# Hybrid conv and HGRN2 layer with two SwiGLU FFNs and gated embedding

A Trainium2 kernel in Tile, and a series of changes to it. Each change is traced through the code, then its result is given.

The kernel builds a list of `Unit` objects, each a matmul of up to 512 columns for both 128-row tiles, and walks their contraction pairs in order. Weights arrive by DMA into `raw` slots and are split by ScalarE and VectorE into float32r high and low parts `wh` and `wl`; TensorE adds three products into a PSUM bank of `ps_a`, and a unit's `epi` evacuates it. Work that follows an epilogue is queued with `defer` and traced after a given number of `tick()` calls, or sooner if `need`, `settle` or `drain` pops it, and the recurrent mixer `hgrn` is a generator advanced one step per tick. Five region pools (`ffn1`, `hgrn`, `merge`, `ffn2`, `ple`) are opened in turn over the same SBUF bytes. Tile derives the semaphores from the traced order and gives each tile a slot of its tag at its first write.

## The reference

~~~python
import jax, jax.numpy as jnp
from jax import lax
import numpy as np
D_MODEL = 2048
BATCH = 1
SEQ = 256
DEPTH = 1
PLE_DIM = 256
CONV_WIDTH = D_MODEL // 2
CONV_K = 3
HG_DK = 128
HG_DV = 128
HG_HEADS = (D_MODEL // 2) // HG_DV
CHUNK = 32
D_FF = ((8 * D_MODEL // 3 + 127) // 128) * 128
LN_EPS = 1e-5
RMS_EPS = 1e-6
ALPHA = (2.0 * DEPTH) ** 0.25
BETA = (8.0 * DEPTH) ** -0.25
MIX_SIZES = (CONV_WIDTH,) * 3 + (HG_HEADS * HG_DK,) * 2 + (HG_HEADS * HG_DV,) * 2 + (D_MODEL,) * 2
MIX_COLS = sum(MIX_SIZES)
kernel_name = "hybrid_conv_hgrn2_macaron_deepnorm"
def _split_points():
    return [int(s) for s in np.cumsum(MIX_SIZES)[:-1]]
def layer_norm(x, g, b):
    xf = x.astype(jnp.float32)
    mu = xf.mean(-1, keepdims=True)
    var = jnp.square(xf - mu).mean(-1, keepdims=True)
    y = (xf - mu) * lax.rsqrt(var + LN_EPS) * g.astype(jnp.float32) + b.astype(jnp.float32)
    return y.astype(x.dtype)
def swiglu(x, w_in, w_out):
    a, u = jnp.split(x @ w_in, 2, axis=-1)
    return (jax.nn.silu(a) * u) @ w_out
def causal_dwconv(u, w):
    return lax.conv_general_dilated(
        u, w[:, None, :].astype(u.dtype), window_strides=(1,), padding=[(CONV_K - 1, 0)],
        dimension_numbers=("NWC", "WIO", "NWC"), feature_group_count=u.shape[-1])
def short_conv_mixer(b_gate, c_gate, h, w_conv):
    return b_gate * causal_dwconv(c_gate * h, w_conv)
def chunked_gla(q, k, v, logf):
    bsz, s, h, dk = q.shape
    dv = v.shape[-1]
    n = s // CHUNK
    def to_chunks(t):
        return t.reshape(bsz, n, CHUNK, h, t.shape[-1]).transpose(1, 0, 3, 2, 4)
    qc, kc, vc, gc = to_chunks(q), to_chunks(k), to_chunks(v), to_chunks(logf)
    causal = jnp.tril(jnp.ones((CHUNK, CHUNK), dtype=bool))[:, :, None]
    def step(state, inp):
        qb, kb, vb, gb = inp
        cum = jnp.cumsum(gb, axis=2)
        o_inter = jnp.einsum('bhck,bhkv->bhcv', qb * jnp.exp(cum), state)
        diff = cum[:, :, :, None, :] - cum[:, :, None, :, :]
        decay = jnp.exp(jnp.where(causal, diff, -jnp.inf))
        scores = jnp.einsum('bhtk,bhsk,bhtsk->bhts', qb, kb, decay)
        o_intra = jnp.einsum('bhts,bhsv->bhtv', scores, vb)
        last = cum[:, :, -1:, :]
        new_state = (jnp.exp(last[:, :, 0, :])[..., None] * state
                     + jnp.einsum('bhsk,bhsv->bhkv', kb * jnp.exp(last - cum), vb))
        return new_state, o_inter + o_intra
    s0 = jnp.zeros((bsz, h, dk, dv), jnp.float32)
    _, o = lax.scan(step, s0, (qc, kc, vc, gc))
    return o.transpose(1, 0, 3, 2, 4).reshape(bsz, s, h, dv)
def hgrn2_mixer(q_raw, f_raw, i_in, g_raw, lower_bound, norm_w):
    bsz, s, _ = q_raw.shape
    f32 = jnp.float32
    q = jax.nn.silu(q_raw.astype(f32)).reshape(bsz, s, HG_HEADS, HG_DK)
    lb = lower_bound.reshape(HG_HEADS, HG_DK)
    f = lb + (1.0 - lb) * jax.nn.sigmoid(f_raw.astype(f32)).reshape(bsz, s, HG_HEADS, HG_DK)
    k = 1.0 - f
    v = i_in.astype(f32).reshape(bsz, s, HG_HEADS, HG_DV)
    o = chunked_gla(q, k, v, jnp.log(f))
    o = o * lax.rsqrt(jnp.mean(jnp.square(o), -1, keepdims=True) + RMS_EPS) * norm_w.astype(f32)
    o = o * jax.nn.silu(g_raw.astype(f32).reshape(bsz, s, HG_HEADS, HG_DV))
    return o.reshape(bsz, s, HG_HEADS * HG_DV).astype(q_raw.dtype)
def setup_inputs(seed: int = 0) -> dict:
    key = jax.random.key(seed)
    ks = jax.random.split(key, 18)
    nrm = lambda k, shape, scale: jax.random.normal(k, shape, jnp.float32) * scale
    L = DEPTH
    return {
        "x": nrm(ks[0], (BATCH, SEQ, D_MODEL), 1.0),
        "p": nrm(ks[1], (L, BATCH, SEQ, PLE_DIM), 1.0),
        "ln_g": 1.0 + nrm(ks[2], (L, 4, D_MODEL), 0.02),
        "ln_b": nrm(ks[3], (L, 4, D_MODEL), 0.02),
        "ffn1_w_in": nrm(ks[4], (L, D_MODEL, 2 * D_FF), D_MODEL ** -0.5),
        "ffn1_w_out": nrm(ks[5], (L, D_FF, D_MODEL), BETA * D_FF ** -0.5),
        "mix_w_in": nrm(ks[6], (L, D_MODEL, MIX_COLS), D_MODEL ** -0.5),
        "conv_w": nrm(ks[7], (L, CONV_K, CONV_WIDTH), CONV_K ** -0.5),
        "hg_lower_bound": nrm(ks[8], (L + 1, HG_HEADS * HG_DK), 0.1),
        "hg_norm_w": 1.0 + nrm(ks[9], (L, HG_DV), 0.02),
        "branch_w_conv": nrm(ks[10], (L, CONV_WIDTH, D_MODEL), BETA * CONV_WIDTH ** -0.5),
        "branch_w_hgrn": nrm(ks[11], (L, HG_HEADS * HG_DV, D_MODEL), BETA * (HG_HEADS * HG_DV) ** -0.5),
        "mix_w_out": nrm(ks[12], (L, D_MODEL, D_MODEL), BETA * D_MODEL ** -0.5),
        "ffn2_w_in": nrm(ks[13], (L, D_MODEL, 2 * D_FF), D_MODEL ** -0.5),
        "ffn2_w_out": nrm(ks[14], (L, D_FF, D_MODEL), BETA * D_FF ** -0.5),
        "ple_w_gate": nrm(ks[15], (L, D_MODEL, D_MODEL), D_MODEL ** -0.5),
        "ple_w_proj": nrm(ks[16], (L, PLE_DIM, D_MODEL), BETA * PLE_DIM ** -0.5),
    }
def reference(x, p, ln_g, ln_b, ffn1_w_in, ffn1_w_out, mix_w_in, conv_w, hg_lower_bound,
              hg_norm_w, branch_w_conv, branch_w_hgrn, mix_w_out, ffn2_w_in, ffn2_w_out,
              ple_w_gate, ple_w_proj):
    lower_bounds = jnp.cumsum(jax.nn.softmax(hg_lower_bound.astype(jnp.float32), axis=0), axis=0)
    splits = _split_points()
    for i in range(DEPTH):
        x = layer_norm(ALPHA * x + 0.5 * swiglu(x, ffn1_w_in[i], ffn1_w_out[i]), ln_g[i, 0], ln_b[i, 0])
        z = x @ mix_w_in[i]
        b_gate, c_gate, h_conv, q_raw, f_raw, i_in, g_raw, gate_conv, gate_hgrn = jnp.split(z, splits, axis=-1)
        y_conv = short_conv_mixer(b_gate, c_gate, h_conv, conv_w[i])
        y_hgrn = hgrn2_mixer(q_raw, f_raw, i_in, g_raw, lower_bounds[i], hg_norm_w[i])
        merged = (jax.nn.sigmoid(gate_conv) * (y_conv @ branch_w_conv[i])
                  + jax.nn.sigmoid(gate_hgrn) * (y_hgrn @ branch_w_hgrn[i]))
        x = layer_norm(ALPHA * x + merged @ mix_w_out[i], ln_g[i, 1], ln_b[i, 1])
        x = layer_norm(ALPHA * x + 0.5 * swiglu(x, ffn2_w_in[i], ffn2_w_out[i]), ln_g[i, 2], ln_b[i, 2])
        ple = jax.nn.sigmoid(x @ ple_w_gate[i]) * (p[i] @ ple_w_proj[i])
        x = layer_norm(ALPHA * x + ple, ln_g[i, 3], ln_b[i, 3])
    return x
_drawn_inputs = setup_inputs
def setup_inputs(seed=0):
    import zlib
    import numpy as np
    out = dict(_drawn_inputs(seed))
    spreads = {}
    factors = {'hg_lower_bound': 8.0, 'hg_norm_w': 8.0}
    for name, (base, spread) in spreads.items():
        noise = np.random.default_rng([zlib.crc32(name.encode()), seed]).standard_normal(out[name].shape)
        drawn = base * np.exp(spread * noise) if base else spread * noise
        out[name] = __import__('jax').numpy.asarray(drawn.astype(out[name].dtype))
    for name, factor in factors.items():
        out[name] = (out[name] * factor).astype(out[name].dtype)
    return out
~~~

## The kernel

This version passes the check below.

~~~python
from bisect import insort
from collections import deque
from contextlib import ExitStack, nullcontext
import concourse.bass as bass
import concourse.tile as tile
from concourse import mybir
from concourse._compat import with_exitstack
from concourse.masks import make_identity
F32 = mybir.dt.float32
F32R = mybir.dt.float32r
I32 = mybir.dt.int32
AF = mybir.ActivationFunctionType
ALU = mybir.AluOpType
PSUM = bass.MemoryType.PSUM
P = 128
D = 2048
S = 256
NT = 2
DFF = 5504
CW = 1024
CC = 512
KG = 2
NRAW = 4
NMAIN = 6
SPLIT = (8, 8)
EARLY = (4, 4, 8)
LATE = (4, 12)
LONG = (12, 4)
EXTRA = {"ffn1": 4, "hgrn": 0, "merge": 0, "ffn2": 3, "ple": 1}
ALPHA = 2.0 ** 0.25
LN_EPS = 1e-5
RMS_EPS = 1e-6
class Stat:
    def __init__(self):
        self.parts = {}
    def get(self, t, k):
        h, l = self.parts[t, k // 4]
        return h[:, k % 4, :], l[:, k % 4, :]
class Unit:
    def __init__(self, stat, w, row, nk, col, width, epi, split=SPLIT):
        self.stat, self.w, self.row, self.nk = stat, w, row, nk
        self.col, self.width, self.epi = col, width, epi
        self.blocks = []
        k = 0
        for n in split:
            end = min(nk, k + n)
            if k < end:
                self.blocks.append([list(range(i, min(end, i + KG))) for i in range(k, end, KG)])
            k = end
@with_exitstack
def hybrid_layer(ctx: ExitStack, tc: tile.TileContext, x, p, ln_g, ln_b, ffn1_w_in, ffn1_w_out, mix_w_in,
                 conv_w, hg_lower_bound, hg_norm_w, branch_w_conv, branch_w_hgrn, mix_w_out,
                 ffn2_w_in, ffn2_w_out, ple_w_gate, ple_w_proj, out):
    nc = tc.nc
    def pool(name, bufs=1, **kw):
        return ctx.enter_context(tc.tile_pool(name=name, bufs=bufs, **kw))
    const = pool("const")
    res = pool("res")
    wp = pool("wp")
    op = pool("op")
    st = pool("st")
    region = {}
    def open_region(kind):
        if "ctx" in region:
            region.pop("ctx").close()
        region["ctx"] = ExitStack()
        region["kind"] = kind
        region["pool"] = region["ctx"].enter_context(tc.tile_pool(name=kind, bufs=1, reuse_waits="tile"))
    def rtile(shape, dtype=F32, **kw):
        return region["pool"].tile(shape, dtype, **kw)
    ps_a = pool("ps_a", 4, space=PSUM)
    ps_t = pool("ps_t", 2, space=PSUM)
    ps_h = pool("ps_h", 2, space=PSUM)
    state = {"tick": 0}
    later = []
    unsettled = set()
    gate = {}
    background = deque()
    def defer(delay, fn):
        insort(later, (state["tick"] + delay, fn), key=lambda e: e[0])
    def step_background():
        while background:
            try:
                next(background[0])
                return True
            except StopIteration:
                background.popleft()
        return False
    def tick():
        state["tick"] += 1
        while later and later[0][0] <= state["tick"]:
            later.pop(0)[1]()
        step_background()
    def drain():
        while later or background:
            if later:
                later.pop(0)[1]()
            else:
                step_background()
    def need(stat, t, k):
        while (t, k // 4) not in stat.parts:
            if later:
                later.pop(0)[1]()
            elif not step_background():
                raise AssertionError("operand never made")
        return stat.get(t, k)
    def gated(part):
        ins, n = gate.get(part, (None, 0))
        gate[part] = (ins, n - 1)
        return tc.issue_after(ins) if n > 0 else nullcontext()
    def settle(c):
        while c in unsettled:
            later.pop(0)[1]()
    ident = const.tile([P, P], F32, name="ident")
    make_identity(nc, ident)
    ones = const.tile([P, 1], F32, name="ones")
    nc.gpsimd.memset(ones, 1.0)
    xt = [res.tile([P, D], F32, tag=f"x{t}", name=f"x{t}") for t in range(NT)]
    xin = x[0].rearrange("(t p) d -> t p d", p=P)
    gbT = const.tile([P, 96], F32, name="gbT")
    rows = const.tile([40, P], F32, name="rows")
    normw = const.tile([P, P], F32, name="normw")
    def load_x(t, c):
        nc.sync.dma_start(xt[t][:, c * CC : (c + 1) * CC], xin[t][:, c * CC : (c + 1) * CC])
    masks = {}
    for b in (1, 2, 4, 8, 16, 32, 64):
        n = 64 // b
        m = const.tile([P, n, b], F32, tag=f"mask{b}", name=f"mask{b}")
        nc.gpsimd.memset(m, 1.0)
        nc.gpsimd.affine_select(out=m, in_=m, compare_op=ALU.is_ge, fill=0.0, base=0,
                                pattern=[[-2 * b, n], [0, b]], channel_multiplier=1)
        nc.gpsimd.affine_select(out=m, in_=m, compare_op=ALU.is_ge, fill=0.0, base=b - 1,
                                pattern=[[2 * b, n], [0, b]], channel_multiplier=-1)
        masks[b] = m
    def transposed(src, nb):
        tp = ps_t.tile([P, CC], F32, tag="tp", name="tp")
        for i in range(nb):
            state["turned"] = nc.tensor.transpose(tp[:, i * P : (i + 1) * P], src[:, i * P : (i + 1) * P], ident).ins
        return tp
    def halves(stat, t, g, src, nb, tag):
        where, bufs = (region["pool"], 4) if tag == "m" else (op, 8)
        h = where.tile([P, 4, P], F32R, tag=tag + "h", name=tag + "h", bufs=bufs)
        l = where.tile([P, 4, P], F32R, tag=tag + "l", name=tag + "l", bufs=bufs)
        hf = h[:, :nb, :].rearrange("p a b -> p (a b)")
        lf = l[:, :nb, :].rearrange("p a b -> p (a b)")
        nc.scalar.copy(hf, src)
        nc.vector.tensor_tensor(out=lf, in0=src, in1=hf.bitcast(F32), op=ALU.subtract)
        stat.parts[t, g] = (h, l)
    def to_stat(stat, t, g, src, nb, tag):
        tp = transposed(src, nb)
        halves(stat, t, g, tp[:, : nb * P], nb, tag)
    def turn_blocks(dst, src, nb):
        cols = src[:, : nb * P].rearrange("p (a b c) -> p a b c", b=4, c=32)
        for q in range(4):
            for b in range(4):
                nc.vector.transpose(dst[32 * b : 32 * b + 32, :nb, 32 * q : 32 * q + 32], cols[32 * q : 32 * q + 32, :, b, :])
    def to_stat_blocks(stat, t, g, src, nb, tag):
        y = rtile([P, 4, P], F32, tag="hT", name="hT", bufs=2)
        turn_blocks(y, src, nb)
        halves(stat, t, g, y[:, :nb, :].rearrange("p a b -> p (a b)"), nb, tag)
    stats = {}
    def ln_stat(t, c):
        if c == 0:
            stats[t] = st.tile([P, 4, 6], F32, tag="bn", name="bn", bufs=2)
        nc.vector.bn_stats(stats[t][:, c, :], xt[t][:, c * CC : (c + 1) * CC])
    def rsqrt_of(v, n, mul, add):
        w = st.tile([P, n], F32, tag=f"w{n}", name="w", bufs=4)
        m = st.tile([P, n], F32, tag=f"n{n}", name="m", bufs=4)
        r = st.tile([P, n], F32, tag=f"r{n}", name="r", bufs=4)
        u = st.tile([P, n], F32, tag=f"u{n}", name="u", bufs=4)
        nc.vector.tensor_scalar(out=w, in0=v, scalar1=4.0 * mul, scalar2=4.0 * add, op0=ALU.mult, op1=ALU.add)
        nc.scalar.activation(r, w, AF.Sqrt)
        nc.vector.tensor_scalar(out=m, in0=v, scalar1=-4.0 * mul, scalar2=-4.0 * add, op0=ALU.mult, op1=ALU.add)
        nc.vector.reciprocal(r, r)
        if n == 1:
            nc.vector.scalar_tensor_tensor(out=u, in0=r, scalar=m, in1=r, op0=ALU.mult, op1=ALU.mult)
        else:
            nc.vector.tensor_tensor(out=u, in0=r, in1=r, op=ALU.mult)
            nc.vector.tensor_tensor(out=u, in0=u, in1=m, op=ALU.mult)
        nc.vector.scalar_tensor_tensor(out=r, in0=u, scalar=3.0, in1=r, op0=ALU.add, op1=ALU.mult)
        return r
    def moments(t, scale):
        mv = st.tile([P, 2], F32, tag="mv", name="mv", bufs=2)
        nc.vector.bn_aggr(mv, stats[t])
        return mv[:, 0:1], rsqrt_of(mv[:, 1:2], 1, 1.0, LN_EPS / scale ** 2)
    def affine_rows(i, c, ts):
        gb = wp.tile([P, KG, CC], F32, tag="raw", name="gb", bufs=NRAW)
        for a, src in enumerate((ln_g, ln_b)):
            nc.sync.dma_start(gb[:, a, :], src[0, i : i + 1, c * CC : (c + 1) * CC].broadcast_to([P, CC]))
        def apply():
            for t in ts:
                xc = xt[t][:, c * CC : (c + 1) * CC]
                nc.vector.tensor_tensor(out=xc, in0=xc, in1=gb[:, 0, :], op=ALU.mult)
                nc.vector.tensor_tensor(out=xc, in0=xc, in1=gb[:, 1, :], op=ALU.add)
            unsettled.remove(c)
        defer(4, apply)
    def layer_norm(t, i, scale, stat):
        mean, r = moments(t, scale)
        def operand(c, xc):
            y = st.tile([P, CC], F32, tag="silu", name="y", bufs=2)
            tp = transposed(xc, 4)
            if t == 0 and c < 2:
                gate["pe"] = state["turned"], 1
            for a in range(4):
                k = i * 16 + 4 * c + a
                nc.scalar.activation(y[:, a * P : (a + 1) * P], tp[:, a * P : (a + 1) * P], AF.Identity,
                                     bias=gbT[:, 48 + k : 49 + k], scale=gbT[:, k : k + 1])
            halves(stat, t, c, y, 4, "x")
        for c in range(4):
            xc = xt[t][:, c * CC : (c + 1) * CC]
            norm = nc.vector.tensor_scalar(out=xc, in0=xc, scalar1=mean, scalar2=r, op0=ALU.subtract, op1=ALU.mult)
            defer((6 if t == 0 else 4) + c, lambda c=c, xc=xc: operand(c, xc))
            if c == 1 and t == 0:
                gate["lo"] = norm.ins, 2
        if t == NT - 1:
            for c in range(4):
                unsettled.add(c)
                defer(16 + 6 * c, lambda c=c: affine_rows(i, c, range(NT)))
    def layer_norm_out(t, gb):
        mean, r = moments(t, 1.0)
        for c in range(4):
            xc = xt[t][:, c * CC : (c + 1) * CC]
            nc.vector.scalar_tensor_tensor(out=xc, in0=xc, scalar=mean, in1=gb[c], op0=ALU.subtract, op1=ALU.mult)
            nc.vector.scalar_tensor_tensor(out=xc, in0=xc, scalar=r, in1=gb[4 + c], op0=ALU.mult, op1=ALU.add)
            nc.sync.dma_start(out[0, t * P : (t + 1) * P, c * CC : (c + 1) * CC], xc)
    units = []
    def ffn(xs, w_in, w_out, ln_i, nxt):
        parts = [(0, 16), (16, 16), (32, 11)]
        for pi, (k0, nk) in enumerate(parts):
            g = Stat()
            ff0 = k0 * P
            ncols = nk * P
            for ci, c0 in enumerate(range(0, ncols, CC)):
                w = min(CC, ncols - c0)
                silu = {}
                def epi_a(t, acc, silu=silu, w=w):
                    silu[t] = st.tile([P, CC], F32, tag="silu", name="silu", bufs=2)
                    nc.scalar.activation(silu[t][:, :w], acc, AF.Silu)
                def epi_u(t, acc, silu=silu, w=w, ci=ci, g=g):
                    h = st.tile([P, CC], F32, tag="h", name="h", bufs=3)
                    nc.vector.tensor_tensor(out=h[:, :w], in0=silu[t][:, :w], in1=acc, op=ALU.mult)
                    defer(2, lambda: to_stat_blocks(g, t, ci, h, w // P, "g"))
                units.append(Unit(xs, w_in, 0, 16, ff0 + c0, w, epi_a, split=(LONG if ln_i else EARLY) if pi + ci == 0 else SPLIT))
                units.append(Unit(xs, w_in, 0, 16, DFF + ff0 + c0, w, epi_u))
            for c in range(4):
                def epi_o(t, acc, c=c, pi=pi):
                    settle(c)
                    xc = xt[t][:, c * CC : (c + 1) * CC]
                    if pi == 0:
                        nc.vector.scalar_tensor_tensor(out=xc, in0=xc, scalar=2.0 * ALPHA, in1=acc,
                                                       op0=ALU.mult, op1=ALU.add)
                    else:
                        nc.vector.tensor_tensor(out=xc, in0=xc, in1=acc, op=ALU.add)
                    if pi == 2:
                        ln_stat(t, c)
                        if c == 3:
                            layer_norm(t, ln_i, 0.5, nxt)
                units.append(Unit(g, w_out, ff0, nk, c * CC, CC, epi_o, split=(12,) if (pi == 2 and c == 3) else SPLIT))
    x0, x1, x2, x3 = Stat(), Stat(), Stat(), Stat()
    w1i, w1o = ffn1_w_in[0], ffn1_w_out[0]
    units.append(("ffn1", lambda: None))
    ffn(x0, w1i, w1o, 0, x1)
    wm = mix_w_in[0]
    lb = const.tile([P, 8], F32, name="lb")
    oml = const.tile([P, 8], F32, name="oml")
    cw = const.tile([P, 24], F32, name="cw")
    def small_loads():
        gb = st.tile([96, P], F32, tag="junk", name="gbr", bufs=1)
        nc.sync.dma_start(gb[0:48, :], ln_g[0, 0:3, :].rearrange("i (k c) -> (i k) c", c=P))
        nc.sync.dma_start(gb[48:96, :], ln_b[0, 0:3, :].rearrange("i (k c) -> (i k) c", c=P))
        nc.sync.dma_start(rows[0:16, :], hg_lower_bound.rearrange("r (h d) -> (r h) d", d=P))
        nc.sync.dma_start(rows[16:40, :], conv_w[0].rearrange("k (b c) -> (k b) c", c=P))
        nc.sync.dma_start(normw, hg_norm_w.broadcast_to([P, P]))
        pin = [st.tile([P, CC], F32, tag="h", name="pin", bufs=3) for t in range(NT)]
        for t in range(NT):
            nc.sync.dma_start(pin[t][:, :256], p[0, 0, t * P : (t + 1) * P, :])
        def place():
            tp = ps_t.tile([P, CC], F32, tag="tp", name="tp")
            nc.tensor.transpose(tp[:, :96], gb, ident[:96, :96])
            nc.vector.tensor_copy(gbT, tp[:, :96])
            for t in range(NT):
                tp = transposed(pin[t], 2)
                ph = const.tile([P, 2, P], F32R, tag=f"ph{t}", name="ph")
                pl = const.tile([P, 2, P], F32R, tag=f"pl{t}", name="pl")
                hf = ph.rearrange("p a b -> p (a b)")
                nc.scalar.copy(hf, tp[:, :256])
                nc.vector.tensor_tensor(out=pl.rearrange("p a b -> p (a b)"), in0=tp[:, :256],
                                        in1=hf.bitcast(F32), op=ALU.subtract)
                pst.parts[t, 0] = (ph, pl)
        defer(8, place)
    def small_inputs():
        tp = ps_t.tile([P, CC], F32, tag="tp", name="tp")
        nc.tensor.transpose(tp[:, :40], rows, ident[:40, :40])
        both = const.tile([P, 16], F32, name="both")
        top = const.tile([P, 8], F32, name="top")
        nc.vector.tensor_copy(both, tp[:, :16])
        nc.vector.tensor_copy(cw, tp[:, 16:40])
        nc.vector.tensor_tensor(out=top, in0=both[:, :8], in1=both[:, 8:], op=ALU.max)
        nc.vector.tensor_tensor(out=both[:, :8], in0=both[:, :8], in1=top, op=ALU.subtract)
        nc.vector.tensor_tensor(out=both[:, 8:], in0=both[:, 8:], in1=top, op=ALU.subtract)
        nc.scalar.activation(both, both, AF.Exp)
        nc.vector.tensor_tensor(out=top, in0=both[:, :8], in1=both[:, 8:], op=ALU.add)
        nc.vector.reciprocal(top, top)
        nc.vector.tensor_tensor(out=lb, in0=both[:, :8], in1=top, op=ALU.mult)
        nc.vector.tensor_tensor(out=oml, in0=both[:, 8:], in1=top, op=ALU.mult)
    def hgrn(j, ys, qT, fT, kT, v, sg):
        AT = rtile([P, 4, NT, P], F32, tag="AT", name="AT")
        suf = rtile([P, 4, S], F32, tag="suf", name="suf")
        kb = rtile([P, 4, S], F32, tag="kb", name="kb")
        nc.gpsimd.memset(suf, 1.0)
        nc.vector.tensor_tensor(out=kb, in0=qT, in1=kT, op=ALU.mult)
        yield
        dg = ps_h.tile([P, CC], F32, tag="hg", name="dg")
        for h in range(4):
            for t in range(NT):
                nc.tensor.matmul(dg[:, h * 2 + t : h * 2 + t + 1], kb[:, h, t * P : (t + 1) * P], ones, start=True, stop=True)
        yield
        nc.vector.tensor_tensor(out=AT.rearrange("p h t c -> p (h t) c"),
                                in0=ident.unsqueeze(1).to_broadcast([P, 8, P]),
                                in1=dg[:, :8].unsqueeze(2).to_broadcast([P, 8, P]), op=ALU.mult)
        nc.gpsimd.tensor_copy(kb, kT)
        yield
        for b in (1, 2, 4, 8, 16, 32, 64):
            n = S // (2 * b)
            def lr(a):
                w = a.rearrange("p h (n two b) -> p (h n) two b", two=2, b=b)
                return w[:, :, 0, :], w[:, :, 1, :]
            q_l, q_r = lr(qT)
            k_l, k_r = lr(kT)
            f_l, f_r = lr(fT)
            s_l, s_r = lr(suf)
            qd = rtile([P, 4, NT, 64], F32, tag="qd", name="qd", bufs=2)
            nc.vector.tensor_tensor(out=qd.rearrange("p h t (n b) -> p (h t n) b", b=b), in0=q_r, in1=f_r, op=ALU.mult)
            if b > 1:
                kd_l, kd_r = lr(kb)
                nc.vector.tensor_tensor(out=kd_l, in0=k_l, in1=s_l, op=ALU.mult)
                kd = kb
            else:
                kd = kT
            yield
            gp = ps_h.tile([P, CC], F32, tag="hg", name="gp")
            for h in range(4):
                for t in range(NT):
                    nc.tensor.matmul(gp[:, (h * 2 + t) * 64 : (h * 2 + t + 1) * 64], kd[:, h, t * P : (t + 1) * P],
                                     qd[:, h, t, :], start=True, stop=True)
            tot_r = f_r[:, :, b - 1 : b].to_broadcast([P, 4 * n, b])
            tot_l = f_l[:, :, b - 1 : b].to_broadcast([P, 4 * n, b])
            nc.vector.tensor_tensor(out=s_l, in0=s_l, in1=tot_r, op=ALU.mult)
            yield
            nc.vector.tensor_tensor(out=f_r, in0=f_r, in1=tot_l, op=ALU.mult)
            yield
            a_r = AT.rearrange("p h t (n two b) -> p (h t) n two b", two=2, b=b)[:, :, :, 1, :]
            nc.vector.copy_predicated(
                a_r, masks[b].bitcast(I32).unsqueeze(1).to_broadcast([P, 8, 64 // b, b]),
                gp.rearrange("p (a n b) -> p a n b", a=8, b=b))
            yield
        qd = rtile([P, 4, P], F32, tag="qd", name="qd", bufs=2)
        nc.vector.tensor_tensor(out=qd, in0=qT[:, :, P:], in1=fT[:, :, P:], op=ALU.mult)
        nc.vector.tensor_tensor(out=kb[:, :, :P], in0=kT[:, :, :P], in1=suf[:, :, :P], op=ALU.mult)
        A01 = suf[:, :, :P]
        yield
        gp = ps_h.tile([P, CC], F32, tag="hg", name="gp")
        for h in range(4):
            nc.tensor.matmul(gp[:, h * P : (h + 1) * P], kb[:, h, :P], qd[:, h, :], start=True, stop=True)
        yield
        nc.scalar.copy(A01, gp.rearrange("p (h c) -> p h c", h=4))
        yield
        for t in range(NT):
            po = ps_h.tile([P, CC], F32, tag="hg", name="po")
            for h in range(4):
                c = slice(h * P, (h + 1) * P)
                if t == 0:
                    nc.tensor.matmul(po[:, c], AT[:, h, 0, :], v[0][:, c], start=True, stop=True)
                else:
                    nc.tensor.matmul(po[:, c], A01[:, h, :], v[0][:, c], start=True, stop=False)
                    nc.tensor.matmul(po[:, c], AT[:, h, 1, :], v[1][:, c], start=False, stop=True)
            yield
            ss = st.tile([P, 4], F32, tag="ss", name="ss", bufs=2)
            junk = st.tile([P, P], F32, tag="junk", name="junk", bufs=1)
            for h in range(4):
                nc.scalar.activation(junk, po[:, h * P : (h + 1) * P], AF.Square, accum_out=ss[:, h : h + 1])
            r = rsqrt_of(ss, 4, 1.0 / P, RMS_EPS)
            yield
            y = st.tile([P, CC], F32, tag="h", name="y", bufs=3)
            for h in range(4):
                c = slice(h * P, (h + 1) * P)
                nc.vector.scalar_tensor_tensor(out=y[:, c], in0=po[:, c], scalar=r[:, h : h + 1], in1=sg[t][:, c],
                                               op0=ALU.mult, op1=ALU.mult)
            yield
            yT = rtile([P, 4, P], F32, tag="qd", name="yT", bufs=2)
            turn_blocks(yT, y, 4)
            halves(ys, t, j, yT.rearrange("p a b -> p (a b)"), 4, "g")
            yield
    ya, yb = Stat(), Stat()
    def hgrn_units(j):
        hold = {}
        v, sg = {}, {}
        def epi_f(t, acc):
            if t == 0:
                for n in ("f", "k", "q"):
                    hold[n] = rtile([P, 4, S], F32, tag=n + "T", name=n + "T")
            s = st.tile([P, CC], F32, tag="h", name="s", bufs=3)
            nc.scalar.activation(s, acc, AF.Sigmoid)
            def fn():
                cols = slice(t * P, (t + 1) * P)
                turn_blocks(hold["f"][:, :, cols], s, 4)
                for h in range(4):
                    i = 4 * j + h
                    nc.vector.tensor_scalar(out=hold["f"][:, h, cols], in0=hold["f"][:, h, cols],
                                            scalar1=oml[:, i : i + 1], scalar2=lb[:, i : i + 1],
                                            op0=ALU.mult, op1=ALU.add)
                nc.vector.tensor_scalar(out=hold["k"][:, :, cols], in0=hold["f"][:, :, cols], scalar1=-1.0, scalar2=1.0,
                                        op0=ALU.mult, op1=ALU.add)
            defer(2, fn)
        def epi_q(t, acc):
            s = st.tile([P, CC], F32, tag="h", name="s", bufs=3)
            nc.scalar.activation(s, acc, AF.Silu)
            defer(2, lambda: turn_blocks(hold["q"][:, :, t * P : (t + 1) * P], s, 4))
        def epi_v(t, acc):
            v[t] = rtile([P, CC], F32, tag=f"v{t}", name="v")
            nc.scalar.copy(v[t], acc)
        def epi_g(t, acc):
            sg[t] = rtile([P, CC], F32, tag=f"sg{t}", name="sg")
            nc.scalar.activation(sg[t], acc, AF.Silu)
            sv = sg[t].rearrange("p (h c) -> p h c", h=4)
            nc.vector.tensor_tensor(out=sv, in0=sv, in1=normw.unsqueeze(1).to_broadcast([P, 4, P]), op=ALU.mult)
            if t == 1:
                background.append(hgrn(j, yb, hold["q"], hold["f"], hold["k"], v, sg))
        for base, epi in ((4 * CW, epi_f), (3 * CW, epi_q), (5 * CW, epi_v), (6 * CW, epi_g)):
            units.append(Unit(x1, wm, 0, 16, base + j * CC, CC, epi, split=LONG if j == 0 and epi is epi_f else SPLIT))
    def conv_units(j):
        cst, hold = {}, {}
        def epi_c(t, acc):
            cst[t] = st.tile([P, CC], F32, tag="silu", name="cst", bufs=2)
            nc.scalar.copy(cst[t], acc)
        def epi_h(t, acc):
            if t == 0:
                hold["u"] = rtile([P, 4, S + 2], F32, tag="uT", name="uT")
                hold["c"] = rtile([P, 4, S], F32, tag="cT", name="cT")
                nc.vector.memset(hold["u"][:, :, 0:2], 0.0)
            u = st.tile([P, CC], F32, tag="h", name="u", bufs=3)
            nc.vector.tensor_tensor(out=u, in0=cst[t], in1=acc, op=ALU.mult)
            def fn():
                uT, cT = hold["u"], hold["c"]
                turn_blocks(uT[:, :, 2 + t * P : 2 + (t + 1) * P], u, 4)
                for h in range(4):
                    i = 4 * j + h
                    o = cT[:, h, t * P : (t + 1) * P]
                    nc.vector.tensor_scalar(out=o, in0=uT[:, h, t * P : (t + 1) * P], scalar1=cw[:, i : i + 1],
                                            scalar2=None, op0=ALU.mult)
                    for kk in (1, 2):
                        nc.vector.scalar_tensor_tensor(out=o, in0=uT[:, h, kk + t * P : kk + (t + 1) * P],
                                                       scalar=cw[:, 8 * kk + i : 8 * kk + i + 1], in1=o,
                                                       op0=ALU.mult, op1=ALU.add)
            defer(2, fn)
        def epi_b(t, acc):
            b = st.tile([P, CC], F32, tag="h", name="b", bufs=3)
            nc.scalar.copy(b, acc)
            def fn():
                z = st.tile([P, CC], F32, tag="h", name="z", bufs=3)
                zv = z.rearrange("p (h c) -> p h c", h=4)
                turn_blocks(zv, b, 4)
                nc.vector.tensor_tensor(out=zv, in0=zv, in1=hold["c"][:, :, t * P : (t + 1) * P], op=ALU.mult)
                halves(ya, t, j, z, 4, "g")
            defer(2, fn)
        for base, epi in ((CW, epi_c), (2 * CW, epi_h), (0, epi_b)):
            units.append(Unit(x1, wm, 0, 16, base + j * CC, CC, epi))
    units.append(("hgrn", small_inputs))
    hgrn_units(0)
    conv_units(0)
    hgrn_units(1)
    conv_units(1)
    ms = Stat()
    mc = {}
    def gate_units(c, first):
        sig = {}
        def epi_s(t, acc):
            sig[t] = st.tile([P, CC], F32, tag="silu", name="sig", bufs=2)
            nc.scalar.activation(sig[t], acc, AF.Sigmoid)
        def epi_y(t, acc):
            if first:
                mc[t, c] = rtile([P, CC], tag=f"m{t}{c}", name="m")
                nc.vector.tensor_tensor(out=mc[t, c], in0=sig[t], in1=acc, op=ALU.mult)
            else:
                m = mc[t, c]
                nc.vector.tensor_tensor(out=sig[t], in0=sig[t], in1=acc, op=ALU.mult)
                nc.vector.tensor_tensor(out=m, in0=m, in1=sig[t], op=ALU.add)
                turn = to_stat_blocks if c < 3 else to_stat
                defer(2, lambda: turn(ms, t, c, m, 4, "g" if c < 2 else "m"))
        base = 7 * CW if first else 7 * CW + D
        units.append(Unit(x1, wm, 0, 16, base + c * CC, CC, epi_s))
        units.append(Unit(ya if first else yb, (branch_w_conv if first else branch_w_hgrn)[0], 0, 8, c * CC, CC, epi_y))
    units.append(("merge", drain))
    for c in range(4):
        gate_units(c, True)
    for c in range(4):
        gate_units(c, False)
    for c in range(4):
        def epi_m(t, acc, c=c):
            settle(c)
            xc = xt[t][:, c * CC : (c + 1) * CC]
            nc.vector.scalar_tensor_tensor(out=xc, in0=xc, scalar=ALPHA, in1=acc, op0=ALU.mult, op1=ALU.add)
            ln_stat(t, c)
            if c == 3:
                layer_norm(t, 1, 1.0, x2)
        units.append(Unit(ms, mix_w_out[0], 0, 16, c * CC, CC, epi_m, split=LATE if c == 3 else SPLIT))
    units.append(("ffn2", lambda: None))
    ffn(x2, ffn2_w_in[0], ffn2_w_out[0], 2, x3)
    pst = Stat()
    gb3 = []
    pp = {}
    units.append(("ple", lambda: None))
    for c in range(4):
        def epi_p(t, acc, c=c):
            pp[t, c] = rtile([P, CC], tag=f"p{t}{c}", name="pp")
            nc.scalar.copy(pp[t, c], acc)
        units.append(Unit(pst, ple_w_proj[0], 0, 2, c * CC, CC, epi_p))
    for c in range(4):
        def epi_s(t, acc, c=c):
            settle(c)
            xc = xt[t][:, c * CC : (c + 1) * CC]
            sig = st.tile([P, CC], F32, tag="silu", name="sig", bufs=2)
            nc.scalar.activation(sig, acc, AF.Sigmoid)
            nc.vector.tensor_tensor(out=sig, in0=sig, in1=pp[t, c], op=ALU.mult)
            nc.vector.scalar_tensor_tensor(out=xc, in0=xc, scalar=ALPHA, in1=sig, op0=ALU.mult, op1=ALU.add)
            ln_stat(t, c)
            if c == 1 and t == 0:
                for a, src in enumerate((ln_g, ln_b)):
                    for cc in range(4):
                        w = rtile([P, CC], tag=f"gb{a}{cc}", name="gb")
                        nc.sync.dma_start(w, src[0, 3:4, cc * CC : (cc + 1) * CC].broadcast_to([P, CC]))
                        gb3.append(w)
            if c == 3:
                layer_norm_out(t, gb3)
        units.append(Unit(x3, ple_w_gate[0], 0, 16, c * CC, CC, epi_s,
                          split=LATE if c == 3 else LONG if c == 0 else SPLIT))
    plan = []
    for u in units:
        if not isinstance(u, Unit):
            kind, n = u[0], EXTRA[u[0]]
            continue
        for blk in u.blocks:
            for ks in blk:
                i = len(plan)
                plan.append((u, ks, kind if (i + 1) * n // (NMAIN + n) > i * n // (NMAIN + n) else "main"))
    raws, pairs = {}, {}
    cur = {"dma": 0, "split": 0}
    room = dict(EXTRA, main=NMAIN)
    def weight_dma():
        i = cur["dma"]
        u, ks, _ = plan[i]
        raw = wp.tile([P, KG, CC], F32, tag="raw", name="raw", bufs=NRAW)
        r0 = u.row + ks[0] * P
        src = u.w[r0 : r0 + len(ks) * P, u.col : u.col + u.width].rearrange("(a p) c -> p a c", p=P)
        nc.sync.dma_start(raw[:, : len(ks), : u.width], src)
        raws[i] = raw
        cur["dma"] += 1
    def weight_split():
        i = cur["split"]
        u, ks, where = plan[i]
        n, w = len(ks), u.width
        raw = raws.pop(i)
        slots, bufs = (wp, NMAIN) if where == "main" else (region["pool"], EXTRA[where])
        h = slots.tile([P, KG, CC], F32R, tag="wh", name="wh", bufs=bufs)
        l = slots.tile([P, KG, CC], F32R, tag="wl", name="wl", bufs=bufs)
        room[where] -= 1
        nc.scalar.copy(h[:, :n, :w], raw[:, :n, :w])
        with gated("lo"):
            nc.vector.tensor_tensor(out=l[:, :n, :w], in0=raw[:, :n, :w], in1=h[:, :n, :w].bitcast(F32), op=ALU.subtract)
        pairs[i] = (h, l)
        cur["split"] += 1
    def feed():
        n = len(plan)
        while True:
            if cur["dma"] < n and cur["dma"] < cur["split"] + NRAW:
                weight_dma()
            elif (cur["split"] < cur["dma"] and room[plan[cur["split"]][2]]
                  and plan[cur["split"]][2] in ("main", region["kind"])):
                weight_split()
            else:
                return
    region["kind"] = ""
    warm = ps_h.tile([P, CC], F32, tag="hg", name="warm")
    for _ in range(6):
        nc.tensor.matmul(warm[:, :P], ident, ident, start=True, stop=True)
    for c in range(4):
        for t in range(NT):
            load_x(t, c)
            defer(0, lambda t=t, c=c: to_stat(x0, t, c, xt[t][:, c * CC : (c + 1) * CC], 4, "x"))
            if c < 2:
                weight_dma()
    defer(12, small_loads)
    gi = 0
    for u in units:
        if not isinstance(u, Unit):
            if u[0] == "merge":
                u[1]()
            open_region(u[0])
            if u[0] != "merge":
                u[1]()
            feed()
            continue
        accs = {}
        nblk = len(u.blocks)
        for bi, blk in enumerate(u.blocks):
            for t in range(NT):
                if bi == 0:
                    accs[t] = ps_a.tile([P, CC], F32, tag="acc", name="acc")
                acc = accs[t][:, : u.width]
                for ii, ks in enumerate(blk):
                    tick()
                    wh, wl = pairs[gi + ii]
                    for a, k in enumerate(ks):
                        sh, sl = need(u.stat, t, k)
                        first, last = k == 0, k == u.nk - 1
                        with gated("pe"):
                            nc.tensor.matmul(acc, sh, wh[:, a, : u.width], start=first, stop=False)
                        nc.tensor.matmul(acc, sh, wl[:, a, : u.width], start=False, stop=False)
                        nc.tensor.matmul(acc, sl, wh[:, a, : u.width], start=False, stop=last)
                    if t == NT - 1:
                        pairs.pop(gi + ii)
                        room[plan[gi + ii][2]] += 1
                        feed()
                if bi == nblk - 1:
                    u.epi(t, acc)
            gi += len(blk)
    drain()
    region.pop("ctx").close()
_INS = ['x', 'p', 'ln_g', 'ln_b', 'ffn1_w_in', 'ffn1_w_out', 'mix_w_in', 'conv_w', 'hg_lower_bound', 'hg_norm_w',
        'branch_w_conv', 'branch_w_hgrn', 'mix_w_out', 'ffn2_w_in', 'ffn2_w_out', 'ple_w_gate', 'ple_w_proj']
_OUTS = [((1, 256, 2048), 'float32')]
def kernel(**inputs):
    import numpy as _np
    import concourse.bacc as _bacc
    import concourse.tile as _tile
    from concourse import mybir as _mybir
    from concourse.bass_utils import run_bass_kernel_spmd as _run
    nc = _bacc.Bacc("TRN2", target_bir_lowering=False, num_devices=1)
    arrays, args = {}, []
    for name in _INS:
        a = _np.ascontiguousarray(inputs[name])
        arrays[f"in_{name}_dram"] = a
        args.append(nc.dram_tensor(f"in_{name}_dram", a.shape, _mybir.dt.from_np(a.dtype), kind="ExternalInput").ap())
    for i, (shape, dtype) in enumerate(_OUTS):
        dt = _mybir.dt.from_np(_np.dtype(dtype))
        args.append(nc.dram_tensor(f"out_{i}_dram", shape, dt, kind="ExternalOutput").ap())
    with _tile.TileContext(nc, schedule_with_timeline_sim=True) as tc:
        hybrid_layer(tc, *args)
    r = _run(nc, [arrays], core_ids=[0])
    got = tuple(r.results[0][f"out_{i}_dram"] for i in range(len(_OUTS)))
    return got[0]
~~~

## The check

Each version is built for the chip and then run in the instruction-level simulator with its race detector on. The run must end, and the outputs must be finite and agree with the reference within bounds. A version can fail by a data race (a PSUM bank conflict among them), a semaphore race, a deadlock, NaN or inf, wrong values, a read of memory that it has not written, or a refusal by the build. The simulator fills memory that was never written with NaN and refuses most reads of bytes that still belong to an earlier tile. Tile gives a tile its slot at its first write; tiles of one tag take their slots in the order in which the code first writes them, while other ready work may be reordered; a deadlock over slots is found when the kernel is built.

## Change 1, to the kernel above

~~~diff
--- before.py
+++ after.py
@@ -54,18 +54,20 @@
     nc = tc.nc
     def pool(name, bufs=1, **kw):
         return ctx.enter_context(tc.tile_pool(name=name, bufs=bufs, **kw))
-    const = pool("const")
-    res = pool("res")
-    wp = pool("wp")
-    op = pool("op")
-    st = pool("st")
+    low = pool("low", side="left")
+    wp = pool("wp", side="left")
+    op = pool("op", side="left")
+    const = pool("const", side="right")
+    res = pool("res", side="right")
+    rp = pool("rp", side="right")
+    st = pool("st", side="right")
     region = {}
     def open_region(kind):
         if "ctx" in region:
             region.pop("ctx").close()
         region["ctx"] = ExitStack()
         region["kind"] = kind
-        region["pool"] = region["ctx"].enter_context(tc.tile_pool(name=kind, bufs=1, reuse_waits="tile"))
+        region["pool"] = region["ctx"].enter_context(tc.tile_pool(name=kind, bufs=1, side="left", reuse_waits="tile"))
     def rtile(shape, dtype=F32, **kw):
         return region["pool"].tile(shape, dtype, **kw)
     ps_a = pool("ps_a", 4, space=PSUM)
@@ -111,9 +113,9 @@
     def settle(c):
         while c in unsettled:
             later.pop(0)[1]()
-    ident = const.tile([P, P], F32, name="ident")
+    ident = low.tile([P, P], F32, name="ident")
     make_identity(nc, ident)
-    ones = const.tile([P, 1], F32, name="ones")
+    ones = low.tile([P, 1], F32, name="ones")
     nc.gpsimd.memset(ones, 1.0)
     xt = [res.tile([P, D], F32, tag=f"x{t}", name=f"x{t}") for t in range(NT)]
     xin = x[0].rearrange("(t p) d -> t p d", p=P)
@@ -184,7 +186,7 @@
         nc.vector.bn_aggr(mv, stats[t])
         return mv[:, 0:1], rsqrt_of(mv[:, 1:2], 1, 1.0, LN_EPS / scale ** 2)
     def affine_rows(i, c, ts):
-        gb = wp.tile([P, KG, CC], F32, tag="raw", name="gb", bufs=NRAW)
+        gb = rp.tile([P, KG, CC], F32, tag="raw", name="gb", bufs=NRAW)
         for a, src in enumerate((ln_g, ln_b)):
             nc.sync.dma_start(gb[:, a, :], src[0, i : i + 1, c * CC : (c + 1) * CC].broadcast_to([P, CC]))
         def apply():
@@ -280,8 +282,8 @@
             nc.vector.tensor_copy(gbT, tp[:, :96])
             for t in range(NT):
                 tp = transposed(pin[t], 2)
-                ph = const.tile([P, 2, P], F32R, tag=f"ph{t}", name="ph")
-                pl = const.tile([P, 2, P], F32R, tag=f"pl{t}", name="pl")
+                ph = low.tile([P, 2, P], F32R, tag=f"ph{t}", name="ph")
+                pl = low.tile([P, 2, P], F32R, tag=f"pl{t}", name="pl")
                 hf = ph.rearrange("p a b -> p (a b)")
                 nc.scalar.copy(hf, tp[:, :256])
                 nc.vector.tensor_tensor(out=pl.rearrange("p a b -> p (a b)"), in0=tp[:, :256],
@@ -549,7 +551,7 @@
     def weight_dma():
         i = cur["dma"]
         u, ks, _ = plan[i]
-        raw = wp.tile([P, KG, CC], F32, tag="raw", name="raw", bufs=NRAW)
+        raw = rp.tile([P, KG, CC], F32, tag="raw", name="raw", bufs=NRAW)
         r0 = u.row + ks[0] * P
         src = u.w[r0 : r0 + len(ks) * P, u.col : u.col + u.width].rearrange("(a p) c -> p a c", p=P)
         nc.sync.dma_start(raw[:, : len(ks), : u.width], src)
~~~

The change splits the SBUF pools between a left and a right side, puts the region pools on the left, moves the `raw` tag to `rp`, and moves `ident`, `ones`, `ph` and `pl` to `low`. Two things are to be checked: whether both sides together fit SBUF while the largest region pool is open, and whether each region pool is the topmost left pool whenever `open_region` closes it.

Per partition, `low` holds 4,640 B (`ident` 512, `ones` padded to 32, `ph` and `pl` 4 × 1,024), `wp` 48 KiB of `wh` and `wl`, `op` 64 KiB. The right side holds `const` 3,456 B, `res` 16 KiB, `rp` 16 KiB and `st` 12,096 B. `weight_dma` and `affine_rows` both draw `raw` from `rp`, so one set of four 4 KiB slots exists. The sum is 163.72 KiB, equal to the sum before the diff because every tile keeps its shape and `bufs`.

The largest region, `hgrn`, has eight 4 KiB groups (`AT`, `suf`, `kb`, two `qd`, `fT`, `kT`, `qT`, `cT`), 8 KiB of `v` and `sg`, and `uT` at 4,128 B: 44.03 KiB. Together that is 207.75 KiB, inside the 224 − 16 KiB that the Trainium skill's page "SBUF — State Buffer" gives.

`low`, `wp` and `op` are entered once, before any region. Only `open_region` opens SBUF pools later, and it runs `region.pop("ctx").close()` first. The final close precedes the unwinding of `ctx`, so the region is always topmost on the left.

Verdict: it passes the check.

Result: the version passed the check.

## Change 2, to the kernel above

~~~diff
--- before.py
+++ after.py
@@ -387,9 +387,8 @@
                 nc.vector.scalar_tensor_tensor(out=y[:, c], in0=po[:, c], scalar=r[:, h : h + 1], in1=sg[t][:, c],
                                                op0=ALU.mult, op1=ALU.mult)
             yield
-            yT = rtile([P, 4, P], F32, tag="qd", name="yT", bufs=2)
-            turn_blocks(yT, y, 4)
-            halves(ys, t, j, yT.rearrange("p a b -> p (a b)"), 4, "g")
+            yield
+            to_stat(ys, t, j, y, 4, "g")
             yield
     ya, yb = Stat(), Stat()
     def hgrn_units(j):
@@ -415,7 +414,10 @@
         def epi_q(t, acc):
             s = st.tile([P, CC], F32, tag="h", name="s", bufs=3)
             nc.scalar.activation(s, acc, AF.Silu)
-            defer(2, lambda: turn_blocks(hold["q"][:, :, t * P : (t + 1) * P], s, 4))
+            def fn():
+                tp = transposed(s, 4)
+                nc.scalar.copy(hold["q"][:, :, t * P : (t + 1) * P], tp.rearrange("p (h c) -> p h c", h=4))
+            defer(3, fn)
         def epi_v(t, acc):
             v[t] = rtile([P, CC], F32, tag=f"v{t}", name="v")
             nc.scalar.copy(v[t], acc)
@@ -442,7 +444,8 @@
             nc.vector.tensor_tensor(out=u, in0=cst[t], in1=acc, op=ALU.mult)
             def fn():
                 uT, cT = hold["u"], hold["c"]
-                turn_blocks(uT[:, :, 2 + t * P : 2 + (t + 1) * P], u, 4)
+                tp = transposed(u, 4)
+                nc.scalar.copy(uT[:, :, 2 + t * P : 2 + (t + 1) * P], tp.rearrange("p (h c) -> p h c", h=4))
                 for h in range(4):
                     i = 4 * j + h
                     o = cT[:, h, t * P : (t + 1) * P]
@@ -452,7 +455,7 @@
                         nc.vector.scalar_tensor_tensor(out=o, in0=uT[:, h, kk + t * P : kk + (t + 1) * P],
                                                        scalar=cw[:, 8 * kk + i : 8 * kk + i + 1], in1=o,
                                                        op0=ALU.mult, op1=ALU.add)
-            defer(2, fn)
+            defer(3, fn)
         def epi_b(t, acc):
             b = st.tile([P, CC], F32, tag="h", name="b", bufs=3)
             nc.scalar.copy(b, acc)
~~~

The change replaces `turn_blocks` with TensorE transposes through `ps_t` for `y`, for q's `s` and for `u`, with a longer `defer` for the last two and an added `yield` before `y`'s. Two things are to be checked: whether the three `h` slots of `st` cover every tile still awaiting its transpose, and whether `qT` and `cT` are completely written before `hgrn` and `epi_b` read them.

A 16-k unit with `SPLIT` calls `epi` after its ticks 12 and 16. `defer(3, fn)` therefore transposes the t = 0 tile of q or `u` at tick 15, before t = 1 writes the next `h` tile. `hgrn` starts after `epi_g` and takes one step per tick: `y` is written in steps 37 and 42, and `to_stat` runs in steps 39 and 44.

Counted in those ticks, `u` is written after 28 and 32 and read at 31 and 35; `b` is written after 44 and 48. So `y` is alone in both spans, and the fullest moment is `b` with `z`, two of three slots. Each `tp` is read in the call that fills it, so the two `ps_t` slots come free without later work.

The t = 1 copy into `qT` is traced three ticks into the v unit, while `hgrn` is appended after the g unit, 29 ticks later. The t = 1 `fn` of `epi_h` runs at tick 3 of the b unit; `epi_b` is first called after tick 12 and reads `cT` at tick 14. Both halves are written first, and Tile orders each read after its traced writer.

Verdict: it passes the check.

Result: the version passed the check.

## Change 3, on top of change 1

~~~diff
--- before.py
+++ after.py
@@ -217,7 +217,7 @@
         if t == NT - 1:
             for c in range(4):
                 unsettled.add(c)
-                defer(16 + 6 * c, lambda c=c: affine_rows(i, c, range(NT)))
+                defer(40 + 20 * c, lambda c=c: affine_rows(i, c, range(NT)))
     def layer_norm_out(t, gb):
         mean, r = moments(t, 1.0)
         for c in range(4):
@@ -405,19 +405,22 @@
             nc.scalar.activation(s, acc, AF.Sigmoid)
             def fn():
                 cols = slice(t * P, (t + 1) * P)
-                turn_blocks(hold["f"][:, :, cols], s, 4)
+                tp = transposed(s, 4)
                 for h in range(4):
                     i = 4 * j + h
-                    nc.vector.tensor_scalar(out=hold["f"][:, h, cols], in0=hold["f"][:, h, cols],
+                    nc.vector.tensor_scalar(out=hold["f"][:, h, cols], in0=tp[:, h * P : (h + 1) * P],
                                             scalar1=oml[:, i : i + 1], scalar2=lb[:, i : i + 1],
                                             op0=ALU.mult, op1=ALU.add)
                 nc.vector.tensor_scalar(out=hold["k"][:, :, cols], in0=hold["f"][:, :, cols], scalar1=-1.0, scalar2=1.0,
                                         op0=ALU.mult, op1=ALU.add)
-            defer(2, fn)
+            defer(3, fn)
         def epi_q(t, acc):
             s = st.tile([P, CC], F32, tag="h", name="s", bufs=3)
             nc.scalar.activation(s, acc, AF.Silu)
-            defer(2, lambda: turn_blocks(hold["q"][:, :, t * P : (t + 1) * P], s, 4))
+            def fn():
+                tp = transposed(s, 4)
+                nc.scalar.copy(hold["q"][:, :, t * P : (t + 1) * P], tp.rearrange("p (h c) -> p h c", h=4))
+            defer(3, fn)
         def epi_v(t, acc):
             v[t] = rtile([P, CC], F32, tag=f"v{t}", name="v")
             nc.scalar.copy(v[t], acc)
@@ -444,7 +447,8 @@
             nc.vector.tensor_tensor(out=u, in0=cst[t], in1=acc, op=ALU.mult)
             def fn():
                 uT, cT = hold["u"], hold["c"]
-                turn_blocks(uT[:, :, 2 + t * P : 2 + (t + 1) * P], u, 4)
+                tp = transposed(u, 4)
+                nc.scalar.copy(uT[:, :, 2 + t * P : 2 + (t + 1) * P], tp.rearrange("p (h c) -> p h c", h=4))
                 for h in range(4):
                     i = 4 * j + h
                     o = cT[:, h, t * P : (t + 1) * P]
@@ -454,17 +458,17 @@
                         nc.vector.scalar_tensor_tensor(out=o, in0=uT[:, h, kk + t * P : kk + (t + 1) * P],
                                                        scalar=cw[:, 8 * kk + i : 8 * kk + i + 1], in1=o,
                                                        op0=ALU.mult, op1=ALU.add)
-            defer(2, fn)
+            defer(3, fn)
         def epi_b(t, acc):
             b = st.tile([P, CC], F32, tag="h", name="b", bufs=3)
             nc.scalar.copy(b, acc)
             def fn():
+                tp = transposed(b, 4)
                 z = st.tile([P, CC], F32, tag="h", name="z", bufs=3)
                 zv = z.rearrange("p (h c) -> p h c", h=4)
-                turn_blocks(zv, b, 4)
-                nc.vector.tensor_tensor(out=zv, in0=zv, in1=hold["c"][:, :, t * P : (t + 1) * P], op=ALU.mult)
+                nc.vector.tensor_tensor(out=zv, in0=tp.rearrange("p (h c) -> p h c", h=4), in1=hold["c"][:, :, t * P : (t + 1) * P], op=ALU.mult)
                 halves(ya, t, j, z, 4, "g")
-            defer(2, fn)
+            defer(3, fn)
         for base, epi in ((CW, epi_c), (2 * CW, epi_h), (0, epi_b)):
             units.append(Unit(x1, wm, 0, 16, base + j * CC, CC, epi))
     units.append(("hgrn", small_inputs))
~~~

The change delays `affine_rows` to `40 + 20 * c` and moves the transposes of `epi_f`, `epi_q`, `epi_h` and `epi_b` to TensorE through `ps_t`, each deferred by three. Two things are to be checked: whether an `affine_rows` forced by `settle` can obtain a `raw` slot without a cycle of waits, and whether `tp` and `h` slots are always freed by readers that can still run.

In `ple`, `settle(c)` is first called 22, 36, 52 and 66 ticks after `layer_norm(t, ln_i, 0.5, nxt)` for t = 1, before the due ticks 40, 60, 80 and 100, so all four are forced. Each pops `affine_rows`, then its `apply`, due four ticks on and sorted ahead of the next. Four unsplit weights can hold `raw`, so `gb` waits for the oldest one's split. That split needs a `wh`/`wl` pair. Seven exist, six main and one extra with a period of seven in `plan`, so it needs the pair freed by the current block's first t = 1 matmuls. Those use `accs[1]`, allocated at `bi == 0`, and finished `x3` parts; they read neither `gb` nor the epilogue. No circle closes, since ready work may pass the waiting `apply`.

Every `tp` is read in the `fn` that fills it. In `epi_f`, `LONG` writes `s` after ticks 14 and 16 and reads them at 17 and 19; `epi_b` holds `b` and `z`. Two of three `h` slots are the maximum, so `z` never makes the reader of `tp` wait for a reader traced later.

Verdict: it passes the check.

Result: the version passed the check.

## Change 4, on top of change 3

~~~diff
--- before.py
+++ after.py
@@ -67,7 +67,7 @@
             region.pop("ctx").close()
         region["ctx"] = ExitStack()
         region["kind"] = kind
-        region["pool"] = region["ctx"].enter_context(tc.tile_pool(name=kind, bufs=1, side="left", reuse_waits="tile"))
+        region["pool"] = region["ctx"].enter_context(tc.tile_pool(name=kind, bufs=1, reuse_waits="tile"))
     def rtile(shape, dtype=F32, **kw):
         return region["pool"].tile(shape, dtype, **kw)
     ps_a = pool("ps_a", 4, space=PSUM)
@@ -113,9 +113,9 @@
     def settle(c):
         while c in unsettled:
             later.pop(0)[1]()
-    ident = low.tile([P, P], F32, name="ident")
+    ident = const.tile([P, P], F32, name="ident")
     make_identity(nc, ident)
-    ones = low.tile([P, 1], F32, name="ones")
+    ones = const.tile([P, 1], F32, name="ones")
     nc.gpsimd.memset(ones, 1.0)
     xt = [res.tile([P, D], F32, tag=f"x{t}", name=f"x{t}") for t in range(NT)]
     xin = x[0].rearrange("(t p) d -> t p d", p=P)
@@ -389,9 +389,8 @@
                 nc.vector.scalar_tensor_tensor(out=y[:, c], in0=po[:, c], scalar=r[:, h : h + 1], in1=sg[t][:, c],
                                                op0=ALU.mult, op1=ALU.mult)
             yield
-            yT = rtile([P, 4, P], F32, tag="qd", name="yT", bufs=2)
-            turn_blocks(yT, y, 4)
-            halves(ys, t, j, yT.rearrange("p a b -> p (a b)"), 4, "g")
+            yield
+            to_stat(ys, t, j, y, 4, "g")
             yield
     ya, yb = Stat(), Stat()
     def hgrn_units(j):
~~~

The change drops `side="left"` from the region pool, moves `ident` and `ones` from `low` to `const`, and sends `hgrn`'s `y` through `to_stat` after an added `yield`. Two things are to be checked: whether the region pool's default side keeps each `open_region` in stack order and within SBUF, and whether `y` holds its `h` slot until the transposes in `to_stat` have read it.

`low` keeps `ph` and `pl`, 4,096 B; `wp` 48 KiB and `op` 64 KiB stand above it. On the right `const` now has 4,000 B, followed by `res` 16 KiB, `rp` 16 KiB and `st` 12,096 B. Moving `ident` and `ones` leaves the sum at 163.72 KiB, and `hgrn`, the widest region at 44.03 KiB with `yT` gone but two `qd` slots still used, brings it to 207.75 of 208 KiB.

All seven pools are entered before the first `open_region`, and no SBUF pool other than a region is entered afterwards. On either side the region is thus the last one in, and it is closed before its successor and before `ctx` unwinds.

`y` is written in steps 37 and 42 of `hgrn`; `to_stat` issues four `nc.tensor.transpose` reads in steps 39 and 44. Tile releases a slot only after all accessors of its tile, these four included. `u` was last read at tick 35 and `b` is first written after tick 44, so no first write of an `h` tile falls inside either span, and three slots serve at most two live tiles.

Verdict: it passes the check.

Result: the version passed the check.
